# A change to a kernel

A Trainium2 kernel in raw Bass. Each change is traced through the code before it is run; then its result is given, and at the end why.

## The inputs

From the reference program:

~~~python
D_MODEL = 1024
BATCH = 1
SEQ = 512
DEPTH = 1
CTX_LEN = 256
GRID_W = 64
HEAD_DIM = 128
N_HEADS_GDN = 4
N_HEADS_RET = 4
W_GDN = N_HEADS_GDN * HEAD_DIM
W_RET = N_HEADS_RET * HEAD_DIM
MIX_WIDTH = W_GDN + W_RET
IN_COLS = 4 * W_GDN + 4 * N_HEADS_GDN + 4 * W_RET
CONV_K = 5
CHUNK = 64
D_FF = ((8 * D_MODEL + 3 * 256 - 1) // (3 * 256)) * 256
ROPE_THETA = 10000.0
ROPE_SEQ_PAIRS = 16
ROPE_ROW_PAIRS = 24
ROPE_COL_PAIRS = 24
HALF = HEAD_DIM // 2
NORM_EPS = 1e-6
DEPTH_2 = 2
D_CONV = D_MODEL
CONV_GROUPS = 8
SHORT_CONV_K = 3
D_RNN = D_MODEL
RNN_HEADS = 4
RNN_HEAD_DIM = D_RNN // RNN_HEADS
RNN_CONV_K = 4
LRU_C = 8.0
N_BRANCH = 2
D_FF_2 = 2816
D_IN = 3 * D_CONV + 2 * D_RNN + N_BRANCH * D_MODEL
SPLITS = (D_CONV, 2 * D_CONV, 3 * D_CONV, 3 * D_CONV + D_RNN, 3 * D_CONV + 2 * D_RNN)
ALPHA = (2.0 * DEPTH_2) ** 0.25
BETA = (8.0 * DEPTH_2) ** -0.25
LN_EPS = 1e-5
_drawn_inputs = setup_inputs
def setup_inputs(seed=0):
    out = dict(first_inputs(seed))
    for name, value in second_inputs(seed + 1).items():
        if name != "x":
            out[name + "_2"] = value
    return out
def setup_inputs(seed=0):
    import zlib
    import numpy as np
    out = dict(_drawn_inputs(seed))
    spreads = {}
    factors = {'gdn_norm_g': 3.252,
     'ret_norm_g': 2.932,
     'b_merge_2': 4.31,
     'rc_b_2': 3.503,
     'rg_b_2': 6.706}
    for name, (base, spread) in spreads.items():
        noise = np.random.default_rng([zlib.crc32(name.encode()), seed]).standard_normal(out[name].shape)
        drawn = base * np.exp(spread * noise) if base else spread * noise
        out[name] = jnp.asarray(drawn.astype(out[name].dtype))
    for name, factor in factors.items():
        out[name] = (out[name] * factor).astype(out[name].dtype)
    return out
~~~

## The kernel

This version passes the check below. Parts that the changes do not touch are left out, as marked.

~~~python
from contextlib import ExitStack, contextmanager
import numpy as np
import concourse.bass as bass
from concourse import mybir
F32 = mybir.dt.float32
F32R = mybir.dt.float32r
U8 = mybir.dt.uint8
ALU = mybir.AluOpType
ACT = mybir.ActivationFunctionType
P = 128
D = 1024
KT = D // P
CTX, LAT = 256, 512
TOK = CTX + LAT
H = 4
NC = TOK // P
NCC = CTX // P
FF = 2816
FT = FF // P
# ... lines 20 to 25 left out
HSCALE = float(P) ** -0.5
TILES = 8
SLOTS, RAW = 4, 2
N_PROJ = 7 * H + 1 + H
N_B1 = N_PROJ + KT + 2 * FT + FT
N_LAYER = 2 * 3 * FT + 3 * KT + 5 * H + 4 * KT + KT
# ... lines 32 to 34 left out
ADA_M = 6 * KT
# ... lines 36 to 41 left out
C_COND, C_ADAB, C_GMIX, C_GFFN = _cols(2 * KT), _cols(ADA_M), _cols(KT), _cols(KT)
C_CONV, C_GDNG, C_RETG, C_FING = _cols(12 * 5), _cols(1), _cols(1), _cols(KT)
C_DTB, C_ALOG, C_RETL = _cols(8), _cols(8), _cols(8)
C_UP, C_DOWN = _cols(1), _cols(1)
C_LAY = _o
L_SC, L_RC, L_RCB, L_RGB, L_BM, L_LNG, L_LNB, L_AP, L_C8, L_N8 = 0, 24, 56, 64, 80, 96, 120, 144, 152, 160
L_W = 168
C_W = C_LAY + LAYERS * L_W
# ... lines 50 to 57 stand in the diff
    @property
    def now(self):
        return self.base + self.k
@contextmanager
def rounds(engine, count, *pers):
    starts = [(t.base, t.k) for t, _ in pers]
    with engine.Fori(0, count) as i:
        for t, n in pers:
            t.base, t.k = i * n + (t.base + t.k), 0
        yield i
        for t, n in pers:
            assert t.k == n, (t.k, n)
    for (t, n), (base, k) in zip(pers, starts):
        t.base, t.k = base, k + count * n
def f32(ap):
    return ap.bitcast(F32)
def build(nc, x_in, stream, ada, params, consts, masks, rope, out, upto=99):
    ctx = ExitStack()
    with ctx:
        base = 16512
        KB = 1024
# ... lines 79 to 81 left out
        acts = at("acts", 0, [P, 34, 2, LAT], F32R)
# ... lines 83 to 104 left out
        XO = 136 * KB
        X = at("X", XO, [P, KT, LAT])
        big = [at(f"big{i}", XO + i * 3104, [P, 776]) for i in range(5)]
        WO = XO + 16 * KB
        w_hi = at("w_hi", WO, [P, SLOTS, TILES, P], F32R)
        w_lo = at("w_lo", WO + 16 * KB, [P, SLOTS, TILES, P], F32R)
        raw = at("raw", WO + 32 * KB, [P, RAW, TILES, P])
        MO = WO + 40 * KB
        ident = at("ident", MO, [P, P])
        ones = at("ones", MO + 512, [P, P])
# ... lines 115 to 123 left out
        epsc = at("epsc", so + 64 + 8 * ADA_M + 192, [P, 8])
        to = (so + 64 + 8 * ADA_M + 224 + 31) // 32 * 32
        tmp = [at(f"tmp{i}", to + i * 2 * KB, [P, LAT]) for i in range(4)]
# ... lines 127 to 133 left out
        ps = [ctx.enter_context(nc.psum_tensor(f"ps{i}", [P, 512], F32)) for i in range(8)]
        pair = lambda j: (acts[:, j, 0, :], acts[:, j, 1, :])
        def sem(name):
            return ctx.enter_context(nc.semaphore(name))
# ... lines 138 to 156 left out
        s_done = sem("done")
        s_dve = sem("dve")
# ... lines 159 to 175 left out
        s_hg = sem("hg")
        s_hh = sem("hh")
        s_hhi = sem("hhi")
        s_hi = sem("hi")
        s_hid = sem("hid")
        s_hm2 = sem("hm2")
        s_hread = sem("hread")
# ... lines 183 to 190 left out
        s_lo = sem("lo")
        s_m2 = sem("m2")
        s_merge = sem("merge")
        s_mg = sem("mg")
        s_mh = sem("mh")
        s_mlo = sem("mlo")
        s_mod = sem("mod")
        s_msq = sem("msq")
        s_na = [sem(f"na{d}") for d in range(2)]
        s_nwT = [sem(f"nwT{d}") for d in range(2)]
        s_out = sem("out")
        s_pre = sem("pre")
        s_pread = sem("pread")
        s_prm = sem("prm")
        s_prod = sem("prod")
        s_qadd = sem("qadd")
# ... lines 207 to 221 left out
        s_sig = sem("sig")
        s_sil = sem("sil")
        s_silu = sem("silu")
        s_spa = sem("spa")
        s_sq = sem("sq")
        s_sqadd = sem("sqadd")
        s_sqx = sem("sqx")
        s_ss = sem("ss")
        s_stat = sem("stat")
        s_std = sem("std")
        s_std0 = sem("std0")
        s_turn = sem("turn")
        s_turned = sem("turned")
        s_var = sem("var")
        s_vn = [sem(f"vn{d}") for d in range(2)]
        s_vp = [sem(f"vp{d}") for d in range(2)]
        s_wT = [sem(f"wT{d}") for d in range(2)]
        s_xc = sem("xc")
        s_xcf = sem("xcf")
        s_xch = sem("xch")
        s_xhi = sem("xhi")
        s_xin = sem("xin")
        s_xlo = sem("xlo")
        s_xn = sem("xn")
        s_xr = sem("xr")
        s_xres = sem("xres")
        s_y = sem("y")
        s_ya = sem("ya")
        s_yaf = sem("yaf")
        s_yah = sem("yah")
        s_yb = sem("yb")
# ... lines 253 to 255 left out
        items = [(kind, h) for kind in ("k", "v", "rk", "rq", "q", "z", "rg") for h in range(H)] + [("ab", 0)]
        WHOLE, CONV, NORMED, ROPED = ("k", "v", "rk", "ab"), ("k", "v", "q"), ("k", "q"), ("rk", "rq")
        count = lambda kinds: [sum(k in kinds for k, _ in items[:i + 1]) for i in range(len(items))]
        n_aux, n_c, n_conv = count(NORMED + ROPED), count(CONV + ROPED), count(CONV)
        n_last_rope = max(i for i, (k, _) in enumerate(items) if k in ROPED)
        pbuf = lambda j: big[j % 2]
        cbuf = lambda j: big[2 + j % 2]
        turned = [(kind, c) for kind in ("k", "v", "rk") for c in range(NC)]
        order = (list(range(NC)), list(range(NCC))[::-1] + list(range(NCC, NC))[::-1])
        DOWN = (4, 5, 6, 7, 0, 1, 2, 3)
        mats = tmp[3][:, :].rearrange("p (a n) -> p a n", a=4)
        block = ctx.enter_context(nc.Block())
        @block.sync
        def _(sp):
            sp.dma_start(prm[:, :], params).then_inc(s_prm, 16)
            sp.dma_start(xin[:, :, :], x_in).then_inc(s_xin, 16)
            def load_ada(g):
                if g >= ADA_GROUPS:
                    sp.wait_ge(s_ada_done, ADA_GROUP * (g - ADA_GROUPS + 1))
# ... lines 275 to 280 left out
            sp.dma_start(tmp[3][:, :], consts[:, 5 * P:9 * P]).then_inc(s_rm4, 16)
            sp.dma_start(ident[:, :], consts[:, 0:P]).then_inc(s_cst, 16)
            sp.dma_start(ones[:, :], consts[:, P:2 * P]).then_inc(s_cst, 16)
# ... lines 284 to 287 left out
            def load_chunk(n, slot):
                sp.dma_start(raw[:, slot, :, :].rearrange("p k n -> p (k n)"),
                             stream[bass.ds(n, 1), :, :].rearrange("a p n -> (a p) n")).then_inc(s_raw[slot], 16)
# ... lines 291 to 296 left out
            with rounds(sp, body, (split, RAW)) as i:
                for s in range(RAW):
                    sp.wait_ge(s_lo, split.up())
                    load_chunk(i * RAW + RAW + s, s)
            for n in range(RAW + body * RAW, N_STREAM):
                sp.wait_ge(s_lo, split.up())
                load_chunk(n, n % RAW)
        @block.gpsimd
        def _(pool):
            hi = Tally()
            def low_part(slot):
                pool.wait_ge(s_hi, hi.up())
                nc.gpsimd.tensor_tensor(w_lo[:, slot, :, :], raw[:, slot % RAW, :, :],
                                        f32(w_hi[:, slot, :, :]), ALU.subtract).then_inc(s_lo, 1)
# ... lines 311 to 316 left out
        def _(pe):
            mm = nc.tensor.matmul
            slot = [0]
            n_hi, n_lo = Tally(), Tally()
            def chunk(outs):
                s = slot[0] % SLOTS
                slot[0] += 1
                pe.wait_ge(s_hi, n_hi.up())
                for k in range(TILES):
                    for o, xh, xl, start, stop in outs(k):
                        mm(o, w_hi[:, s, k, :], xh, start=start, stop=False, skip_group_check=True)
                        mm(o, w_hi[:, s, k, :], xl, start=False, stop=False, skip_group_check=True)
                pe.wait_ge(s_lo, n_lo.up())
                for k in range(TILES):
                    for o, xh, xl, start, stop in outs(k):
                        last = mm(o, w_lo[:, s, k, :], xh, start=False, stop=stop, skip_group_check=True)
                last.then_inc(s_done, 1)
# ... lines 334 to 347 left out
            for i, (kind, h) in enumerate(items + [(None, 0)] * 2):
# ... lines 349 to 361 left out
                if i >= 2:
                    kind, h = items[i - 2]
                    j = i - 2
                    if kind in NORMED + ROPED:
# ... lines 366 to 369 left out
                        src = cbuf(j) if kind in NORMED else pbuf(j)
# ... lines 371 to 387 left out
            for q in range(H):
# ... lines 389 to 392 left out
                for t in range(NC):
                    for kk in range(2):
# ... lines 395 to 397 left out
                        xh, xl = (h1[:, k, a, t * P:(t + 1) * P] for a in range(2))
# ... lines 399 to 409 left out
            for j, (src, c) in enumerate(turned):
# ... lines 411 to 414 left out
                src = {"k": kT, "v": vfm, "rk": rkT}[src]
# ... lines 416 to 551 left out
            for j in range(2 * H):
                if j == 0:
                    pe.wait_ge(s_go[0], 4)
                    pe.wait_ge(s_go[1], 4)
                if j >= 2:
                    pe.wait_ge(s_hread, j - 1)
                pe.wait_ge(s_hsq, j + 1)
# ... lines 559 to 586 stand in the diff
                        acts[:, 8 + k, 1, :] if isinstance(k, int) else acts[:, bass.ds(k + 8, 1), 1, :]
                    pe.wait_ge(s_hid, n_hid.up())
                    pe.wait_ge(s_hi, n_hi.up())
                    for i, m in enumerate(seq):
                        if a and i == 4:
                            pe.wait_ge(s_prod, n_prod.now + 2)
# ... lines 593 to 631 stand in the diff
                    if h == 0:
                        pe.wait_ge(s_ya, n_mix["ya"].now)
                    if h:
                        pe.wait_ge(s_gelu, n_mix["gate"].up(2))
                    for j in range(4):
                        chunk(x_outs(ps[j]))
                    if h:
                        pe.wait_ge(s_sig, n_mix["half"].up())
                    pe.wait_ge(s_xc, n_mix["xc"].up(2))
                    def gates(t):
                        g, m, k = t // 4, (t // 2) % 2, t % 2
                        return [(ps[4 + 2 * g + m][:, :], *pair(32 + k), k == 0, k == 1)]
                    chunk(gates)
                n_mix["gate"].up(2)
                n_mix["half"].up(1)
                banks_read = (n_mix["gate"].now, n_mix["half"].now)
                ready = n_mix["yb"].up(KT)
                with rounds(pe, 4, (n_hi, 8), (n_lo, 8), (n_mix["merge"], 2)):
                    for j in range(2):
                        if j == 0:
                            pe.wait_ge(s_ya, n_mix["ya"].now)
                            pe.wait_ge(s_yb, ready)
                            pe.wait_ge(s_gelu, banks_read[0])
                            pe.wait_ge(s_sig, banks_read[1])
                        pe.wait_ge(s_merge, n_mix["merge"].up())
                        b = 4 * j
                        chunk(lambda k: [(ps[b][:, :], *pair(8 + k), k == 0, k == KT - 1)])
# ... lines 659 to 669 stand in the diff
            A = nc.scalar.activation
            step = Tally()
            def link(ins):
                ins.then_inc(s_act, 1)
                act.wait_ge(s_act, step.up())
            slot = [0]
            loaded, used = [Tally(), Tally()], Tally()
            def hi_part():
                s = slot[0] % SLOTS
                slot[0] += 1
                act.wait_ge(s_raw[s % RAW], loaded[s % RAW].up(16))
                A(w_hi[:, s, :, :], raw[:, s % RAW, :, :], ACT.Copy).then_inc(s_hi, 1)
            def done():
                act.wait_ge(s_done, used.up())
                hi_part()
            chunks = lambda n: ((used, n), (loaded[0], 8 * n), (loaded[1], 8 * n))
# ... lines 686 to 688 left out
            for k in range(KT):
                if k >= 2:
                    act.wait_ge(s_sqadd, k - 1)
                A(big[k % 2][:, 0:TOK], xin[:, k, :], ACT.Square).then_inc(s_sq, 1)
# ... lines 693 to 695 left out
            A(big[3][:, CTX:TOK], ps[1][:, :], ACT.Sqrt, scale=1.0 / D, bias=epsc[:, 0:1]).then_inc(s_std0, 1)
# ... lines 697 to 702 left out
            for i in range(n + 2):
# ... lines 704 to 743 left out
                if 0 <= j < n and items[j][0] in CONV:
                    kind, h = items[j]
                    act.wait_ge(s_cdone, n_c[j])
                    dst, c = {"k": kT, "q": qT, "v": vfm}[kind], cbuf(j)
# ... lines 748 to 813 left out
            for s in range(NC):
                both = [(d, order[d][s], 4 * d, gt[d]) for d in range(2)]
                for d, c, b, t in both:
                    act.wait_ge(s_dm[d], s + 1)
                    A(t[0][:, :, :], t[0][:, :, :], ACT.Exp).then_inc(s_e[d], 1)
                    if c >= NCC:
                        if s > NCC:
                            act.wait_ge(s_god[d], s - NCC)
                        A(t[6][:, :, :].rearrange("p h n -> p (h n)"), ps[b][:, :], ACT.Exp).then_inc(s_eg[d], 1)
# ... lines 823 to 838 left out
                for d, c, b, t in both:
                    act.wait_ge(s_wT[d], s + 1)
                    A(t[7][:, :, :].rearrange("p h n -> p (h n)"), ps[b][:, :], ACT.Copy,
                      scale=-1.0).then_inc(s_nwT[d], 1)
# ... lines 843 to 846 left out
            act.dma_start(X[:, :, :], x_in[:, :, CTX:TOK]).then_inc(s_xres, 16)
            for j in range(2 * H):
                src = (ogdn if j < H else oret)[:, j % H, :]
                if j >= 2:
                    act.wait_ge(s_hss, j - 1)
                A(tmp[j % 2][:, :], src, ACT.Square).then_inc(s_hsq, 1)
# ... lines 853 to 856 left out
                if j < H:
                    A(tmp[2][:, :], a[:, :], ACT.Sqrt, scale=1.0 / P, bias=epsc[:, 0:1]).then_inc(s_hstd, 1)
                else:
                    A(tmp[2][:, :], b[:, :], ACT.Square, scale=1.0 / P).then_inc(s_hm2, 1)
                    act.wait_ge(s_hvar, j - H + 1)
                    A(tmp[2][:, :], tmp[2][:, :], ACT.Sqrt, bias=epsc[:, 0:1]).then_inc(s_hstd, 1)
                act.wait_ge(s_yf, j + 1)
                A(acts[:, j, 0, :], tmp[3][:, :], ACT.Copy).then_inc(s_yh, 1)
# ... lines 865 to 870 stand in the diff
                        act.wait_ge(s_qadd, qadd.up())
                    A(tmp[i % 2][:, :], X[:, k, :], ACT.Square).then_inc(s_sqx, 1)
                qadd.up(2)
                act.wait_ge(s_stat, stat.up())
# ... lines 875 to 883 stand in the diff
                      ACT.Copy).then_inc(s_xhi, 1)
            def ffn():
                with rounds(act, FT // 2, *chunks(4), (prod, 2)) as i:
                    for j in range(2):
                        done()
                        A(tmp[0][:, :], ps[2 * j][:, :], ACT.Silu).then_inc(s_silu, 1)
                        done()
                        act.wait_ge(s_prod, 2 + prod.up())
                        A(acts[:, bass.ds(i * 2 + (8 + j), 1), 0, :], tmp[1][:, :], ACT.Copy).then_inc(s_hh, 1)
                with rounds(act, FT // SLOTS, *chunks(SLOTS)):
                    for _ in range(SLOTS):
                        done()
                for _ in range(FT % SLOTS):
                    done()
            for m in range(KT):
                done()
            norm(range(KT), mean=False, keep=True)
            ffn()
            norm(DOWN, mean=False)
            if upto < 5:
# ... lines 904 to 910 stand in the diff
                for f in range(KT):
                    b = 3 * (f % 2)
                    done()
                    A(mt[0][:, 0:LAT], ps[b][:, :], ACT.Copy).then_inc(s_cs, 1)
                    done()
                    done()
                    act.wait_ge(s_yaf, yaf.up())
                    A(acts[:, 8 + f, 0, :], mt[3][:, 0:LAT], ACT.Copy).then_inc(s_yah, 1)
                def rows(h, j):
                    done()
                    A(mt[j][:, 3:LAT + 3], ps[j][:, :], ACT.Copy).then_inc(s_xr, 1)
                def split_rows():
                    for j in range(2):
                        act.wait_ge(s_xcf, xcf.up())
                        A(acts[:, 32 + j, 0, :], mt[2 + j][:, 0:LAT], ACT.Copy).then_inc(s_xch, 1)
                def split_h(h):
                    for j in range(2):
                        act.wait_ge(s_hg, hg.up())
                        A(acts[:, 16 + 2 * h + j, 0, :], mt[4 + j][:, 0:LAT], ACT.Copy).then_inc(s_ybh, 1)
                def roots():
                    act.wait_ge(s_m2, m2.up())
                    for j in range(2):
                        A(mt[8 + j][:, 0:LAT], mt[8 + j][:, 0:LAT], ACT.Sqrt).then_inc(s_root, 1)
                for h in range(H):
# ... lines 935 to 939 left out
                    for j in range(2):
# ... lines 941 to 943 left out
                        if h:
                            act.wait_ge(s_yb, yb.up())
                        A(mt[4 + j][:, 0:LAT], ps[2 + j][:, :], ACT.Gelu_apprx_tanh).then_inc(s_gelu, 1)
                    done()
                    for j in range(2):
                        f = 2 * h + j
                        A(mt[6 + j][:, 0:LAT], ps[4 + j][:, :], ACT.Sigmoid, bias=lay[:, L_RGB + f:L_RGB + f + 1])
                        last = A(mt[8 + j][:, 0:LAT], ps[6 + j][:, :], ACT.Sigmoid,
                                 bias=lay[:, L_RGB + KT + f:L_RGB + KT + f + 1])
                    last.then_inc(s_sig, 1)
                    act.wait_ge(s_sig, sig.up())
                    for j in range(2):
                        f = 2 * h + j
                        A(mt[10 + j][:, 0:LAT], mt[8 + j][:, 0:LAT], ACT.Exp, scale=lay[:, L_C8 + f:L_C8 + f + 1])
                        A(mt[12 + j][:, 0:LAT], mt[8 + j][:, 0:LAT], ACT.Tanh,
                          scale=lay[:, L_N8 + f:L_N8 + f + 1]).then_inc(s_ath, 1)
                roots()
                split_h(H - 1)
                yb.up(2)
                with rounds(act, 4, *chunks(8), (merge, 2)) as i:
                    for j in range(2):
                        b, m = 4 * j, i * 2 + j
                        done()
                        done()
                        A(tmp[0][:, :], ps[b + 1][:, :], ACT.Sigmoid,
                          bias=lay[:, bass.ds(m + L_BM, 1)]).then_inc(s_mg, 1)
                        done()
                        done()
                        A(tmp[1][:, :], ps[b + 3][:, :], ACT.Sigmoid,
                          bias=lay[:, bass.ds(m + (L_BM + KT), 1)]).then_inc(s_mg, 1)
                        act.wait_ge(s_merge, 2 + merge.up())
                        A(acts[:, bass.ds(m + 24, 1), 0, :], tmp[2][:, :], ACT.Copy).then_inc(s_mh, 1)
                for _ in range(KT):
                    done()
                norm(range(KT))
                ffn()
                norm(DOWN)
            act.dma_start(out, X[:, :, :]).then_inc(s_res, 16)
            act.wait_ge(s_res, 16)
        @block.vector
        def _(dve):
            V = nc.vector
            TT, TS, STT, CP = V.tensor_tensor, V.tensor_scalar, V.scalar_tensor_tensor, V.tensor_copy
            step = Tally()
            def link(ins):
                ins.then_inc(s_dve, 1)
                dve.wait_ge(s_dve, step.up())
            flat = lambda t: t[:, :, :].rearrange("p h n -> p (h n)")
            for j, v in ((0, EPS), (1, P * EPS), (2, 0.0), (3, 0.0), (4, LN_EPS)):
                last = V.memset(epsc[:, j:j + 1], v)
# ... lines 994 to 999 stand in the diff
            for k in range(KT):
                dve.wait_ge(s_sq, k + 1)
                if k == 0:
                    CP(acc[:, 0:TOK], big[0][:, 0:TOK]).then_inc(s_sqadd, 1)
                else:
                    dve.wait_ge(s_sqadd, k)
                    TT(acc[:, 0:TOK], acc[:, 0:TOK], big[k % 2][:, 0:TOK], ALU.add).then_inc(s_sqadd, 1)
            dve.wait_ge(s_sqadd, KT)
            dve.sem_inc(s_acc, 1)
# ... lines 1009 to 1017 left out
            dve.sem_inc(s_mod, 1)
            for k in range(KT):
# ... lines 1020 to 1022 left out
                TS(b[:, CTX:TOK], xin[:, k, CTX:TOK], coef[:, 0, k:k + 1], mod[:, k, 0:1], ALU.mult,
                   ALU.add).then_inc(s_hval, 1)
                dve.wait_ge(s_hhi, k + 1)
                TT(h1[:, k, 1, :], b[:, 0:TOK], f32(h1[:, k, 0, :]), ALU.subtract).then_inc(s_h1, 1)
            n = len(items)
            for i in range(n + 2):
                if i < n and items[i][0] in CONV + ROPED:
# ... lines 1030 to 1046 left out
                    else:
                        if n_c[i] == 2 * H + 1:
                            dve.wait_ge(s_rope, 16)
                        dst, o, m = (rkT, 0, TOK) if kind == "rk" else (rqT, 2 * TOK, LAT)
                        TT(dst[:, h, :], b[:, 0:m], rope_sb[:, o:o + m], ALU.mult).then_inc(s_cdone, 1)
# ... lines 1052 to 1054 left out
                if j >= 0 and items[j][0] in NORMED:
                    kind, h = items[j]
                    dst, m = (kT, TOK) if kind == "k" else (qT, LAT)
# ... lines 1058 to 1060 left out
                if j >= 0 and items[j][0] in ROPED:
# ... lines 1062 to 1064 left out
                    if kind == "rk":
                        TT(c[:, 0:CTX], ps[5][:, 0:CTX], rope_sb[:, TOK:TOK + CTX], ALU.mult)
                        TT(c[:, CTX:TOK], ps[4][:, :], rope_sb[:, TOK + CTX:2 * TOK], ALU.mult).then_inc(s_aux_read, 1)
                        dst, m = rkT, TOK
                    else:
                        TT(c[:, 0:LAT], ps[4][:, :], rope_sb[:, 2 * TOK + LAT:], ALU.mult).then_inc(s_aux_read, 1)
                        dst, m = rqT, LAT
# ... lines 1072 to 1120 left out
            for j, (src, c) in enumerate(turned):
                dve.wait_ge(s_turn, j + 1)
                dst = {"k": ktok, "v": vtok, "rk": rktok}[src]
# ... lines 1124 to 1157 left out
            def merge(dst, d, rows, lev, src):
# ... lines 1159 to 1216 left out
            for j in range(2 * H):
                src = (ogdn if j < H else oret)[:, j % H, :]
# ... lines 1219 to 1221 left out
                if j >= H:
                    dve.wait_ge(s_hm2, j - H + 1)
                    STT(tmp[2][:, :], a[:, :], 1.0 / P, tmp[2][:, :], ALU.mult, ALU.subtract).then_inc(s_hvar, 1)
                    dve.wait_ge(s_hvar, j - H + 1)
                    link(STT(src, b[:, :], -1.0 / P, src, ALU.mult, ALU.add))
                dve.wait_ge(s_hstd, j + 1)
                link(V.reciprocal(tmp[2][:, :], tmp[2][:, :]))
                link(TT(src, src, tmp[2][:, :], ALU.mult))
                dve.sem_inc(s_hread, 1)
                STT(tmp[3][:, :], src, gn, z, ALU.mult, ALU.mult).then_inc(s_yf, 1)
                dve.wait_ge(s_yf, j + 1)
# ... lines 1233 to 1239 stand in the diff
                for i, k in enumerate([*seq, None]):
                    if k is not None:
                        ready(i)
                        residual(k).then_inc(s_pre, 1)
                        pre.up()
                    if i == 1:
                        dve.wait_ge(s_sqx, sqx.up())
                        CP(q, tmp[0][:, :]).then_inc(s_qadd, 1)
                        qadd.up()
                    elif i > 1:
                        dve.wait_ge(s_sqx, sqx.up())
                        dve.wait_ge(s_qadd, qadd.now)
# ... lines 1252 to 1280 stand in the diff
                if i < KT - 1:
                    dve.wait_ge(s_out, out_t.up())
                else:
                    dve.wait_ge(s_done, done.up())
            def hidden():
                with rounds(dve, FT // 2, (done, 4), (silu, 2), (prod, 2), (hh, 2), (hid, 2)) as i:
                    for j in range(2):
                        dve.wait_ge(s_hid, hid.now)
                        dve.wait_ge(s_silu, silu.up())
                        dve.wait_ge(s_done, done.up(2))
                        TT(tmp[1][:, :], tmp[0][:, :], ps[2 * j + 1][:, :], ALU.mult).then_inc(s_prod, 1)
                        dve.wait_ge(s_prod, 2 + prod.up())
                        dve.wait_ge(s_hh, hh.up())
                        TT(acts[:, bass.ds(i * 2 + (8 + j), 1), 1, :], tmp[1][:, :],
                           f32(acts[:, bass.ds(i * 2 + (8 + j), 1), 0, :]), ALU.subtract).then_inc(s_hid, 1)
                        hid.up()
                done.up(FT - 1)
            def modulated(part):
                return lambda k: STT(X[:, k, :], ps[k][:, :], mod[:, KT * part + k, 0:1], X[:, k, :],
                                     ALU.mult, ALU.add)
            done.up(N_PROJ)
            dve.wait_ge(s_xres, 16)
            norm(range(KT), modulated(2), chunk_ready, mean=False, keep=True,
                 g=lambda k: coef[:, 2, k:k + 1], b=lambda k: mod[:, 3 * KT + k, 0:1])
            hidden()
            norm(DOWN, modulated(5), down_ready, mean=False, g=lambda k: prm[:, C_FING + k:C_FING + k + 1])
# ... lines 1307 to 1313 stand in the diff
                       (gelu, KT), (yaf, KT), (xcf, KT), (m2, H), (hg, KT), (merged, KT), (ya, KT), (mlo, KT), (hid, 44),
                       (xlo, 24), (step, LAYER_STEPS)]
            def scaled_x():
                dve.wait_ge(s_xlo, xlo.now)
                for k in range(KT):
                    last = TS(X[:, k, :], X[:, k, :], ALPHA, None, ALU.mult)
                last.then_inc(s_dve, 1)
                step.up()
            def ln(j):
                c = lambda base: (lambda k: lay[:, base + KT * j + k:base + KT * j + k + 1])
                return dict(g=c(L_LNG), b=c(L_LNB))
            half = lambda k: STT(X[:, k, :], ps[k][:, :], 0.5, X[:, k, :], ALU.mult, ALU.add)
            whole = lambda k: TT(X[:, k, :], X[:, k, :], ps[k][:, :], ALU.add)
            with rounds(dve, LAYERS, *tallies) as l:
# ... lines 1328 to 1334 left out
                for f in range(KT):
                    b = 3 * (f % 2)
                    dve.wait_ge(s_cs, cs.up())
                    dve.wait_ge(s_done, done.up(2))
# ... lines 1339 to 1343 left out
                    dve.wait_ge(s_done, done.up())
                    dve.wait_ge(s_ya, ya.now)
                    TT(mt[3][:, 0:LAT], y, ps[b + 2][:, :], ALU.mult).then_inc(s_yaf, 1)
                    dve.wait_ge(s_yaf, yaf.up())
                    dve.wait_ge(s_yah, yah.up())
                    TT(acts[:, 8 + f, 1, :], mt[3][:, 0:LAT], f32(acts[:, 8 + f, 0, :]), ALU.subtract).then_inc(s_ya, 1)
# ... lines 1350 to 1353 left out
                for h in range(H + 1):
# ... lines 1355 to 1390 left out
                    if h < H:
# ... lines 1392 to 1402 left out
                        dve.wait_ge(s_m2, m2.up())
                done.up(5 * H)
                with rounds(dve, 4, (done, 8), (mg, 4), (merged, 2), (mh, 2), (mlo, 2), (step, 4)) as i:
                    for j in range(2):
# ... lines 1407 to 1410 left out
                        dve.wait_ge(s_done, done.up(4))
                        link(TT(tmp[1][:, :], tmp[1][:, :], ps[b + 2][:, :], ALU.mult))
                        dve.wait_ge(s_mlo, mlo.now)
                        TT(tmp[2][:, :], tmp[0][:, :], tmp[1][:, :], ALU.add).then_inc(s_merge, 1)
                        dve.wait_ge(s_merge, 2 + merged.up())
                        dve.wait_ge(s_mh, mh.up())
                        p = i * 2 + (24 + j)
                        TT(acts[:, bass.ds(p, 1), 1, :], tmp[2][:, :], f32(acts[:, bass.ds(p, 1), 0, :]),
                           ALU.subtract).then_inc(s_mlo, 1)
# ... lines 1420 to 1426 left out
def _tiles(w):
    k, m = w.shape
    return w.reshape(k // P, P, m // P, P).transpose(2, 1, 0, 3).reshape(m // P, P, -1)
# ... lines 1430 to 1433 left out
def _stream(a):
    out = np.zeros((N_STREAM, P, TILES * P), np.float32)
    at = [0]
    def put(chunks):
        n = len(chunks)
        out[at[0]:at[0] + n] = chunks
        at[0] += n
    def put_ffn(w1, w2):
        n = w1.shape[1] // 2
        put(np.stack([_tiles(w1[:, :n]), _tiles(w1[:, n:])], 1).reshape(2 * FT, P, -1))
        put(_rows(w2))
    w = a["w_in"][0]
    W = H * P
    for c in (W, 2 * W, 4 * W + 16 + W, 4 * W + 16, 0, 3 * W, 4 * W + 16 + 3 * W):
        put(_tiles(w[:, c:c + W]))
    gates = np.zeros((D, P), np.float32)
    gates[:, 0:16] = w[:, 4 * W:4 * W + 16]
    put(_tiles(gates))
    rv = w[:, 4 * W + 16 + 2 * W:4 * W + 16 + 3 * W]
    put(rv.reshape(4, 2, P, W).transpose(0, 2, 1, 3).reshape(4, P, -1))
    put(_tiles(a["w_out"][0]))
    put_ffn(a["w_ffn_in"][0], a["w_ffn_out"][0])
    for l in range(LAYERS):
        put_ffn(a["ffn_w1_2"][l, 0], a["ffn_w2_2"][l, 0])
        b, c, v, xr, yr, ga, gb = (_tiles(a["w_in_2"][l][:, i * D:(i + 1) * D]) for i in range(7))
        put(np.stack([c, v, b], 1).reshape(3 * KT, P, -1))
        for h in range(H):
            put(xr[2 * h:2 * h + 2])
            put(yr[2 * h:2 * h + 2])
            g = a["rg_w_2"][l][:, h].reshape(2, 2, P, 2, P)
            put(g.transpose(2, 0, 3, 1, 4).reshape(1, P, -1))
        put(np.stack([_tiles(a["w_out_conv_2"][l]), ga, _tiles(a["w_out_rnn_2"][l]), gb], 1).reshape(4 * KT, P, -1))
        put(_tiles(a["w_o_2"][l]))
        put_ffn(a["ffn_w1_2"][l, 1], a["ffn_w2_2"][l, 1])
    assert at[0] == N_CHUNKS
    return out
def _params(a):
    p = np.zeros((P, C_W), np.float32)
    def put(at, v):
        p[:, at:at + v.shape[1]] = v
# ... lines 1474 to 1491 left out
def _constants():
# ... lines 1493 to 1498 left out
    row = np.broadcast_to(i[None, :] + 1.0, (P, P)).astype(np.float32)
# ... lines 1500 to 1517 left out
    scale = np.float32(HSCALE)
# ... lines 1519 to 1544 left out
~~~

## The check

Each version is built for the chip and then run in the instruction-level simulator with its race detector on. The run must end, and the outputs must be finite and agree with the reference within bounds. A version can fail by a data race, a semaphore race, a deadlock, NaN or inf, wrong values, a read of memory that it has not written, or a refusal by the build. The simulator fills memory that was never written with NaN and refuses most reads of bytes that still belong to an earlier tile.

## Change 1, to the kernel above

~~~diff
--- before.py
+++ after.py
@@ -50,8 +50,8 @@
 LAYER_STEPS = 157
 N_SP = NC * 8 + 8 + LAYERS * KT
 class Tally:
-    def __init__(self):
-        self.base, self.k = 0, 0
+    def __init__(self, start=0):
+        self.base, self.k = start, 0
     def up(self, n=1):
         self.k += n
         return self.base + self.k
@@ -559,28 +559,52 @@
                 src = ogdn if j < H else oret
                 mm(ps[2 * (j % 2)][:, :], ones[:, :], tmp[j % 2][:, :], start=True, stop=True)
                 mm(ps[2 * (j % 2) + 1][:, :], ones[:, :], src[:, j % H, :], start=True, stop=True).then_inc(s_hss, 1)
-            n_pre, n_q, n_x, n_prod, n_hid = Tally(), Tally(), Tally(), Tally(), Tally()
+            n_pre, n_q, n_x, n_prod, n_hid = Tally(), Tally(), Tally(), Tally(), Tally(1)
             def x_outs(bank, wait=None):
                 return lambda k: [(bank[:, :], *pair(k), k == 0, k == KT - 1)]
-            def norm_sums(seq, mean=True):
-                for i, k in enumerate(seq):
-                    pe.wait_ge(s_pre, n_pre.up())
-                    if mean:
-                        mm(ps[seq[0]][:, :], ones[:, :], X[:, k, :], start=(i == 0), stop=(i == KT - 1),
-                           skip_group_check=True)
+            def opening(banks, ready, first=0):
+                slots = [(slot[0] + j) % SLOTS for j in range(SLOTS)]
+                slot[0] += SLOTS
+                pe.wait_ge(s_hi, n_hi.up(SLOTS))
+                pe.wait_ge(s_lo, n_lo.up(SLOTS))
+                def tile(j, k):
+                    xh, xl = pair(first + k)
+                    o, s = ps[banks[j]][:, :], slots[j]
+                    mm(o, w_hi[:, s, k, :], xh, start=(k == 0), stop=False, skip_group_check=True)
+                    mm(o, w_hi[:, s, k, :], xl, start=False, stop=False, skip_group_check=True)
+                    return mm(o, w_lo[:, s, k, :], xh, start=False, stop=(k == KT - 1), skip_group_check=True)
+                for k in range(KT - 2):
+                    ready()
+                    for j in range(SLOTS):
+                        tile(j, k)
+                for j in range(SLOTS):
+                    for k in (KT - 2, KT - 1):
+                        if j == 0:
+                            ready()
+                        last = tile(j, k)
+                    last.then_inc(s_done, 1)
+            def x_ready():
+                pe.wait_ge(s_xlo, n_x.up())
+            def normed(seq, product, mean=True):
+                for i in range(KT + 2):
+                    if i < KT:
+                        product(i, seq[i])
+                    if i >= 2:
+                        pe.wait_ge(s_pre, n_pre.up())
+                        if mean:
+                            mm(ps[seq[0]][:, :], ones[:, :], X[:, seq[i - 2], :], start=(i == 2),
+                               stop=(i == KT + 1), skip_group_check=True)
                 pe.wait_ge(s_qadd, n_q.up(KT))
                 mm(ps[seq[1]][:, :], ones[:, :], tmp[2][:, :], start=True, stop=True).then_inc(s_stat, 1)
             def ffn(mean=True):
-                ready = n_x.up(KT)
-                with rounds(pe, FT // 2, (n_hi, 4), (n_lo, 4), (n_prod, 2)):
+                pe.wait_ge(s_prod, n_prod.up(2))
+                opening((0, 1, 2, 3), x_ready)
+                with rounds(pe, FT // 2 - 1, (n_hi, 4), (n_lo, 4), (n_prod, 2)):
                     for j in range(2):
-                        if j == 0:
-                            pe.wait_ge(s_xlo, ready)
                         pe.wait_ge(s_prod, n_prod.up())
                         chunk(x_outs(ps[2 * j]))
                         chunk(x_outs(ps[2 * j + 1]))
-                first = [True]
-                def down(k, seq, a, b, tiles=False):
+                def down(k, seq, a):
                     s = slot[0] % SLOTS
                     slot[0] += 1
                     hh, hl = acts[:, 8 + k, 0, :] if isinstance(k, int) else acts[:, bass.ds(k + 8, 1), 0, :], \
@@ -593,39 +617,58 @@
                         mm(ps[m][:, :], w_hi[:, s, m, :], hh, start=a, stop=False, skip_group_check=True)
                         mm(ps[m][:, :], w_hi[:, s, m, :], hl, start=False, stop=False, skip_group_check=True)
                     pe.wait_ge(s_lo, n_lo.up())
-                    for i, m in enumerate(seq):
-                        last = mm(ps[m][:, :], w_lo[:, s, m, :], hh, start=False, stop=b, skip_group_check=True)
-                        if b and i < KT - 1:
-                            last.then_inc(s_out, 1)
+                    for m in seq:
+                        last = mm(ps[m][:, :], w_lo[:, s, m, :], hh, start=False, stop=False, skip_group_check=True)
                     last.then_inc(s_done, 1)
                 seq = DOWN
-                down(0, seq, True, False)
-                down(1, seq, False, False)
+                down(0, seq, True)
+                down(1, seq, False)
                 with rounds(pe, 4, (n_hi, 4), (n_lo, 4), (n_hid, 4)) as i:
                     for j in range(4):
-                        down(i * 4 + (2 + j), seq, False, False)
-                for k in range(18, FT):
-                    down(k, seq, False, k == FT - 1)
-                norm_sums(seq, mean)
-            pe.wait_ge(s_y, KT)
-            for m in range(KT):
-                chunk(x_outs(ps[m]))
-            norm_sums(range(KT), mean=False)
+                        down(i * 4 + (2 + j), seq, False)
+                for k in range(18, FT - 2):
+                    down(k, seq, False)
+                slots = [(slot[0] + j) % SLOTS for j in range(2)]
+                slot[0] += 2
+                pe.wait_ge(s_hid, n_hid.up(2))
+                pe.wait_ge(s_hi, n_hi.up(2))
+                pe.wait_ge(s_lo, n_lo.up(2))
+                def product(i, m):
+                    for j, s in enumerate(slots):
+                        hh, hl = pair(8 + FT - 2 + j)
+                        mm(ps[m][:, :], w_hi[:, s, m, :], hh, start=False, stop=False, skip_group_check=True)
+                        mm(ps[m][:, :], w_hi[:, s, m, :], hl, start=False, stop=False, skip_group_check=True)
+                        last = mm(ps[m][:, :], w_lo[:, s, m, :], hh, start=False, stop=(j == 1),
+                                  skip_group_check=True)
+                    if i < KT - 1:
+                        last.then_inc(s_out, 1)
+                    else:
+                        last.then_inc(s_done, 2)
+                normed(seq, product, mean)
+            n_y = Tally()
+            def product(i, m):
+                if i == 0:
+                    opening((0, 1, 2, 3), lambda: pe.wait_ge(s_y, n_y.up()))
+                elif i >= SLOTS:
+                    chunk(x_outs(ps[m]))
+            pe.wait_ge(s_y, 2 * H - 1)
+            normed(range(KT), product, mean=False)
             ffn(mean=False)
             if upto < 5:
                 return
-            n_mix = {q: Tally() for q in ("ya", "xc", "yb", "merge", "half", "gate")}
+            n_mix = {q: Tally() for q in ("xc", "yb", "merge", "half", "gate")}
+            n_mix["ya"], n_mix["mlo"] = Tally(1), Tally(1)
             tallies = [(n_hi, N_LAYER), (n_lo, N_LAYER), (n_pre, 24), (n_q, 24), (n_x, 24), (n_prod, 44),
                        (n_hid, 44), (n_mix["ya"], KT), (n_mix["xc"], KT), (n_mix["yb"], KT),
-                       (n_mix["merge"], KT), (n_mix["half"], H), (n_mix["gate"], KT)]
+                       (n_mix["merge"], KT), (n_mix["half"], H), (n_mix["gate"], KT), (n_mix["mlo"], KT)]
             with rounds(pe, LAYERS, *tallies):
                 ffn()
-                pe.wait_ge(s_xlo, n_x.up(KT))
-                for f in range(KT):
+                opening((0, 1, 2, 3), x_ready)
+                for f in range(1, KT):
                     b = 3 * (f % 2)
                     if f >= 2:
                         pe.wait_ge(s_ya, n_mix["ya"].up())
-                    for j in range(3):
+                    for j in range(f == 1, 3):
                         chunk(x_outs(ps[b + j]))
                 n_mix["ya"].up(2)
                 for h in range(H):
@@ -659,11 +702,13 @@
                         chunk(x_outs(ps[b + 1]))
                         chunk(lambda k: [(ps[b + 2][:, :], *pair(16 + k), k == 0, k == KT - 1)])
                         chunk(x_outs(ps[b + 3]))
-                pe.wait_ge(s_merge, n_mix["merge"].now + 2)
-                pe.wait_ge(s_mlo, n_mix["merge"].now)
-                for m in range(KT):
-                    chunk(lambda k: [(ps[m][:, :], *pair(24 + k), k == 0, k == KT - 1)])
-                norm_sums(range(KT))
+                pe.wait_ge(s_merge, n_mix["merge"].now + 1)
+                def product(i, m):
+                    if i == 0:
+                        opening((0, 1, 2, 3), lambda: pe.wait_ge(s_mlo, n_mix["mlo"].up()), first=24)
+                    elif i >= SLOTS:
+                        chunk(lambda k: [(ps[m][:, :], *pair(24 + k), k == 0, k == KT - 1)])
+                normed(range(KT), product)
                 ffn()
         @block.scalar
         def _(act):
@@ -865,6 +910,7 @@
             pre, qadd, xn = Tally(), Tally(), Tally()
             stat, var, prod = Tally(), Tally(), Tally()
             def norm(seq, mean=True, keep=False):
+                A(epsc[:, 7:8], epsc[:, 0:1], ACT.Ln)
                 for i, k in enumerate(seq):
                     act.wait_ge(s_pre, pre.up())
                     if i >= 2:
@@ -875,9 +921,10 @@
                 if mean:
                     A(tmp[0][:, :], ps[seq[0]][:, :], ACT.Square, scale=1.0 / D).then_inc(s_msq, 1)
                     act.wait_ge(s_var, var.up())
-                    A(tmp[1][:, :], tmp[1][:, :], ACT.Sqrt, bias=epsc[:, 4:5]).then_inc(s_std, 1)
+                    link(A(tmp[1][:, :], tmp[1][:, :], ACT.Ln, bias=epsc[:, 4:5]))
                 else:
-                    A(tmp[1][:, :], ps[seq[1]][:, :], ACT.Sqrt, scale=1.0 / D, bias=epsc[:, 0:1]).then_inc(s_std, 1)
+                    link(A(tmp[1][:, :], ps[seq[1]][:, :], ACT.Ln, scale=1.0 / D, bias=epsc[:, 0:1]))
+                A(tmp[1][:, :], tmp[1][:, :], ACT.Exp, scale=-0.5).then_inc(s_std, 1)
                 for k in range(KT):
                     act.wait_ge(s_xn, xn.up())
                     A(acts[:, k, 0, :], (tmp[2 + k % 2][:, :] if keep else X[:, k, :]),
@@ -904,7 +951,7 @@
                 return
             yaf, xcf, sig, m2, hg, yb, merge = (Tally() for _ in range(7))
             tallies = [*chunks(N_LAYER), (pre, 24), (qadd, 24), (xn, 24), (stat, 3), (var, 3), (prod, 44),
-                       (yaf, KT), (xcf, KT), (sig, H), (m2, H), (hg, KT), (yb, KT), (merge, KT)]
+                       (yaf, KT), (xcf, KT), (sig, H), (m2, H), (hg, KT), (yb, KT), (merge, KT), (step, 3)]
             with rounds(act, LAYERS, *tallies):
                 ffn()
                 norm(DOWN)
@@ -994,6 +1041,8 @@
             last.then_inc(s_eps, 1)
             dve.sem_inc(s_prod, 2)
             dve.sem_inc(s_merge, 2)
+            for free in (s_hid, s_ya, s_mlo):
+                dve.sem_inc(free, 1)
             dve.wait_ge(s_cst, 64)
             link(CP(lmask[:, :, :].rearrange("p a n -> p (a n)"), masks_in[:, :]))
             acc = big[2]
@@ -1233,7 +1282,8 @@
                 dve.wait_ge(s_yh, j + 1)
                 TT(acts[:, j, 1, :], tmp[3][:, :], f32(acts[:, j, 0, :]), ALU.subtract).then_inc(s_y, 1)
             done, sqx, stat, msq = Tally(), Tally(), Tally(), Tally()
-            std, xhi, silu, hh, out_t, prod, pre, qadd, xn, var, hid, xlo = (Tally() for _ in range(12))
+            std, xhi, silu, hh, out_t, prod, pre, qadd, xn, var, xlo = (Tally() for _ in range(11))
+            hid = Tally(1)
             def norm(seq, residual, ready, mean=True, g=None, b=None, keep=False):
                 q = tmp[2][:, :]
                 dve.wait_ge(s_dve, step.now)
@@ -1252,29 +1302,39 @@
                         TT(q, q, tmp[(i - 1) % 2][:, :], ALU.add).then_inc(s_qadd, 1)
                         qadd.up()
                 dve.wait_ge(s_stat, stat.up())
-                mb = ps[seq[0]][:, :]
+                r, nm = tmp[1][:, :], tmp[3][:, :]
                 if mean:
+                    TS(nm, ps[seq[0]][:, :], -1.0 / D, None, ALU.mult)
                     dve.wait_ge(s_msq, msq.up())
                     STT(tmp[1][:, :], ps[seq[1]][:, :], 1.0 / D, tmp[0][:, :], ALU.mult, ALU.subtract).then_inc(s_var, 1)
                     var.up()
                 dve.wait_ge(s_std, std.up())
+                dve.wait_ge(s_pre, pre.now)
                 if mean:
                     dve.wait_ge(s_var, var.now)
-                link(V.reciprocal(tmp[1][:, :], tmp[1][:, :]))
-                dve.wait_ge(s_pre, pre.now)
-                for k in range(KT):
-                    if keep and k:
-                        dve.wait_ge(s_xlo, xlo.now)
-                    dst = tmp[2 + k % 2][:, :] if keep else X[:, k, :]
-                    src = X[:, k, :]
-                    if mean:
-                        link(STT(X[:, k, :], mb, -1.0 / D, X[:, k, :], ALU.mult, ALU.add))
-                    link(TT(dst, src, tmp[1][:, :], ALU.mult))
-                    TS(dst, dst, g(k), b(k) if b else None, ALU.mult, *([ALU.add] if b else [])).then_inc(s_xn, 1)
-                    dve.wait_ge(s_xn, xn.up())
-                    dve.wait_ge(s_xhi, xhi.up())
-                    TT(acts[:, k, 1, :], dst, f32(acts[:, k, 0, :]), ALU.subtract).then_inc(s_xlo, 1)
-                    xlo.up()
+                    link(TT(nm, nm, r, ALU.mult))
+                row = lambda k: tmp[2 + k % 2][:, :] if keep else X[:, k, :]
+                for k in range(KT + 1):
+                    if k < KT:
+                        if keep and k > 1:
+                            dve.wait_ge(s_xlo, xlo.now)
+                        last = TT(row(k), X[:, k, :], r, ALU.mult)
+                    if k:
+                        if k < KT:
+                            last.then_inc(s_dve, 1)
+                        dve.wait_ge(s_xn, xn.now)
+                        dve.wait_ge(s_xhi, xhi.up())
+                        TT(acts[:, k - 1, 1, :], row(k - 1), f32(acts[:, k - 1, 0, :]), ALU.subtract).then_inc(s_xlo, 1)
+                        xlo.up()
+                    if k < KT:
+                        if k == 0:
+                            last.then_inc(s_dve, 1)
+                        dve.wait_ge(s_dve, step.up())
+                        if mean:
+                            link(TT(row(k), row(k), nm, ALU.add))
+                        TS(row(k), row(k), g(k), b(k) if b else None, ALU.mult,
+                           *([ALU.add] if b else [])).then_inc(s_xn, 1)
+                        xn.up()
             def chunk_ready(_):
                 dve.wait_ge(s_done, done.up())
             def down_ready(i):
@@ -1307,7 +1367,8 @@
             if upto < 5:
                 return
             cs, yah, xr, xch, ybh, sig, ath, root, mg, mh, gelu = (Tally() for _ in range(11))
-            yaf, xcf, m2, hg, merged, ya, mlo = (Tally() for _ in range(7))
+            yaf, xcf, m2, hg, merged = (Tally() for _ in range(5))
+            ya, mlo = Tally(1), Tally(1)
             tallies = [(done, N_LAYER), (sqx, 24), (stat, 3), (msq, 3), (std, 3), (xhi, 24), (silu, 44), (hh, 44),
                        (out_t, 14), (prod, 44), (pre, 24), (qadd, 24), (xn, 24), (var, 3), (cs, KT), (yah, KT),
                        (xr, KT), (xch, KT), (ybh, KT), (sig, H), (ath, KT), (root, KT), (mg, 2 * KT), (mh, KT),
~~~

### Trace

1. Hunks in order.
 - `Tally` gains a start value.
 - PE: `n_hid` starts at 1. `opening` runs four chunks over banks 0-3. `normed` interleaves products with waits on `s_pre`. `ffn` opens with `opening`, and its last two down chunks move into `product`, with `s_done` +2 at the end.
 - PE out-projection: waits `s_y` at 7, then runs `normed`. In the layers, `n_mix["ya"]` and `n_mix["mlo"]` start at 1; the conv part and the closing projection use `opening`.
 - ACT `norm`: an Ln into `epsc[:, 7:8]`, then Ln and Exp(-0.5) in place of Sqrt. `(step, 3)` is added.
 - DVE: increments of 1 on `s_hid`, `s_ya`, `s_mlo`. `norm` is rewritten with `nm` in `tmp[3]` and pipelined rows. `hid`, `ya`, `mlo` start at 1.

2. Do the link counts still match? ACT `norm` has one `link` on either branch, so three norms per layer make 3, which matches `(step, 3)`. DVE with mean: old 1 + 8*2 = 17. New: `link(TT(nm, nm, r, ...))` 1, plus per row one `step.up()` and one `link`, again 17. `LAYER_STEPS = 157` still holds.

3. Does `nm` in `tmp[3]` collide with the rows? `row(k)` is `tmp[2 + k % 2]` only under `keep`, and the `keep` call has `mean=False`, where `nm` is never written. Exp(-0.5*Ln(v)) is v to the power -1/2, so dropping the reciprocal is right in value.

4. Initial increments: `s_hid`, `s_ya` and `s_mlo` each receive 1 from DVE, and their printed tallies on PE and DVE start at 1. For `s_hid`, `down(0)` waits for 2, which is the first hidden tile. These agree.

5. Heads into `opening`. PE waits `pe.wait_ge(s_y, 2 * H - 1)`, that is 7, reached by the last TT of head j=6. Head j=7 has its sums in `ps[2 * (j % 2)]` = `ps[2]` and in `ps[3]`. `opening` writes banks 0-3, and its `ready` for k=0 asks for `s_y` 1 only. Has head 7 been read by then? DVE reads its `a` and `b` after the increment to 7: `STT(tmp[2][:, :], a[:, :], ...)` and then `STT(src, b[:, :], ...)`. The lines binding `a` and `b` are left out, but the PE lines place those sums only in banks 2 and 3. No printed wait orders `tile(2, 0)` after these reads; the old wait for `KT` = 8 did. The exposure is real. By time, six matmuls of 512 columns come before the first write to `ps[2]`, so the reads may well finish first.

6. Out-projection through `normed(range(KT), product, mean=False)`. The PE stream is:
 - i=0: `opening`, +4 on `s_done`. i=1: nothing.
 - i=2: no product, wait `s_pre` 1. i=3: wait `s_pre` 2.
 - i=4: chunk for bank 4, `s_done` +5 in all, then wait `s_pre` 3.
 - i=5, 6, 7: the chunks for banks 5, 6 and 7, each behind the preceding `s_pre` wait.
 The wait stands outside `if mean`, so it holds here too.

7. Who raises `s_pre` to 3? DVE `norm`: trip 0 does `ready`, `residual`, `s_pre` 1. Trip 1 does `ready`, `residual`, `s_pre` 2, and then `if i == 1: dve.wait_ge(s_sqx, sqx.up())`, a wait for 1. The third residual comes in trip 2, after that wait. So `s_pre` 3 needs `s_sqx` 1.

8. Who raises `s_sqx` to 1? ACT's `A(tmp[i % 2][:, :], X[:, k, :], ACT.Square).then_inc(s_sqx, 1)` inside `norm`. Ahead of that call in the ACT stream stands `for m in range(KT): done()`, and `done` is `act.wait_ge(s_done, used.up())`. Eight chunks of this projection must complete before ACT enters `norm`. Is `used` perhaps behind the real chunk number, giving slack? The following `ffn` does `done()` and then reads `ps[2 * j]` for Silu, so `used` must equal the chunk number there, and the eight calls cover exactly these chunks.

9. The circle: ACT waits for the sixth to eighth chunk; PE issues the sixth only after `s_pre` 3; DVE gives `s_pre` 3 only after `s_sqx` 1; ACT gives that only after the eighth chunk. With `s_done` at +5, ACT passes five `done()` calls and stops at the sixth. Weight supply does not alter this. The old code issued all eight chunks before `norm_sums`, so no circle existed. This one closes on every schedule.

10. Same shape in `ffn`. ACT makes 22 `done()` calls (5*4 + 2) before `norm(DOWN)`. The last two chunks signal only through `last.then_inc(s_done, 2)` at i=7. PE stops at i=4 on `s_pre` 3, DVE on `s_sqx`, ACT on the 21st call. The layer projection repeats the pattern.

11. A further place is the mean norm. DVE issues `TS(nm, ps[seq[0]][:, :], ...)` after `s_stat`, now before `dve.wait_ge(s_msq, ...)`, while ACT's Square reads the same bank after the same `s_stat`. The Trainium skill's PSUM page counts two engines reading one bank and quadrant at once as a collision. The first mean norm lies in the layers, beyond the stop of step 9.

12. Weighing. The wait circle at the first `normed` is certain on all schedules and rests wholly on printed lines. The unordered reuse of banks 2 and 3 lies slightly earlier in the program and could be reported as a data race instead; by time its reads likely finish first, and its operand bindings are left out. The read-read collision comes later. The forecast is a hang in the out-projection's norm, with a data race as the main alternative.

Verdict before the run: it deadlocks (chance of passing: 3 in 100).

### Result

The version failed with a data race.

~~~text
PsumBankConflict: PSUM bank conflict (core 0): Activation READ(ps3) and the earlier PE WRITE(ps3) both use PSUM bank 3, partitions 0-31, and nothing orders them: the earlier instruction is PE instruction #3007 and engine Activation is only synchronized with PE instructions through #2995.
Prior Instruction I-3838 :  PE Matmult out=[dt.float32@ps3_set:[[512, 128], [1, 512]]] in=[dt.float32r@acts_50_set:[[34816, 128], [1, 512]], dt.float32r@w_lo_81_set:[[4096, 128], [1, 128]]] start_tensor_calc=False stop_tensor_calc=False tile_size=(128, 128) tile_position=(0, 0) 
Current Instruction I-8656 : ACT Activation wait:S[hread]>=7 out=[dt.float32@tmp2_96_set:[[512, 128], [1, 512]]] in=[dt.float32@ps3_set:[[512, 128], [1, 512]], 0, 0.0078125, 0] func=ActivationFunctionType.Square  update:S[hm2]++1
~~~

## Trying a fix

Step 5 found it: PE #3007 is `opening`'s write to `ps3`, and the ACT Square is head 7's read, synchronized only through PE #2995. Waiting for `s_hread` 8 keeps the early start. Steps 9 to 11's wait circles and shared bank read are mended too.

~~~diff
--- before.py
+++ after.py
@@ -652,5 +652,5 @@
                 elif i >= SLOTS:
                     chunk(x_outs(ps[m]))
-            pe.wait_ge(s_y, 2 * H - 1)
+            pe.wait_ge(s_hread, 2 * H)
             normed(range(KT), product, mean=False)
             ffn(mean=False)
@@ -910,7 +910,9 @@
             pre, qadd, xn = Tally(), Tally(), Tally()
             stat, var, prod = Tally(), Tally(), Tally()
-            def norm(seq, mean=True, keep=False):
+            def norm(seq, mean=True, keep=False, held=FT % SLOTS):
                 A(epsc[:, 7:8], epsc[:, 0:1], ACT.Ln)
                 for i, k in enumerate(seq):
+                    if i >= KT - held:
+                        done()
                     act.wait_ge(s_pre, pre.up())
                     if i >= 2:
@@ -941,9 +943,5 @@
                     for _ in range(SLOTS):
                         done()
-                for _ in range(FT % SLOTS):
-                    done()
-            for m in range(KT):
-                done()
-            norm(range(KT), mean=False, keep=True)
+            norm(range(KT), mean=False, keep=True, held=KT)
             ffn()
             norm(DOWN, mean=False)
@@ -1021,7 +1019,5 @@
                         act.wait_ge(s_merge, 2 + merge.up())
                         A(acts[:, bass.ds(m + 24, 1), 0, :], tmp[2][:, :], ACT.Copy).then_inc(s_mh, 1)
-                for _ in range(KT):
-                    done()
-                norm(range(KT))
+                norm(range(KT), held=KT)
                 ffn()
                 norm(DOWN)
@@ -1305,6 +1301,6 @@
                 r, nm = tmp[1][:, :], tmp[3][:, :]
                 if mean:
+                    dve.wait_ge(s_msq, msq.up())
                     TS(nm, ps[seq[0]][:, :], -1.0 / D, None, ALU.mult)
-                    dve.wait_ge(s_msq, msq.up())
                     STT(tmp[1][:, :], ps[seq[1]][:, :], 1.0 / D, tmp[0][:, :], ALU.mult, ALU.subtract).then_inc(s_var, 1)
                     var.up()
~~~

`s_hread` 8 follows every read of head 7's banks, and `opening` still waits for each `s_y`. With the `done()` calls among the squares, the sixth to eighth chunks and the last two down chunks find the squares they need already issued; the totals stay 8 and 22. `TS` now follows ACT's read of its bank and precedes the `s_var` increment. The risk left is an unseen alias in a left-out line, or Ln and Exp accuracy; a pass is likelier than not. Chance of passing: 77 in 100.

The patched version passed the check.

The pass confirms that `s_hread` 8 orders head 7's bank reads before `opening`; it was not run on a chip. The patch cures the race and gives up the overlap of the first tiles with head 7's normalization, keeping that with its gating and split. The message shows head 7's `b` as `ps3`; that its `a` is `ps2` rests on a left-out binding. The `done()` and `TS` edits were not tested alone, so neither is proven separately.

## Why change 1 failed

The rule is the check's: two engines' accesses to one PSUM bank and quadrant need an order. The old wait for `s_y` at `KT` supplied it, since head 7's last increment follows its bank reads.

A chip is exposed too. The Trainium skill's PSUM page reports an error and wrong data for overlapping accesses to one bank and quadrant, and a late read would find projection sums written with `start=True`.

The trace in hindsight. Step 5 found the missing order, then discounted it: "the reads may well finish first". Six matmuls of lead time are no semaphore wait, and the check runs a race detector. The message even lists PE's write as the earlier of the two accesses, against the guess by time in steps 5 and 12. The step also named only DVE's reads, while ACT's printed `Square` of `b[:, :]` is the access that was caught. Step 12 ranked the hang first although it conceded that the bank reuse lies earlier. The hang needs PE to get past the opening, whose early tiles are already unordered against ACT's read.

The circle of steps 6 to 10 follows from the printed code, but no run showed it. The patched version lacks it: `norm` calls `done()` before each Square of a projection, and before the last two Squares of a down product.

Step 11's double read of `ps[seq[0]]` was not reached by the failing run either. In the patched version `TS` waits for `s_msq`, so ACT's read comes first.

To carry over. When a change lowers a wait so that matmuls start before the last producer step, list every engine that still accesses those PSUM banks and find a chain of waits that orders each access; one wait may cover several, as `s_hread` 8 covers ACT's read through `s_hm2`. A missing order is a race whatever the likely timing, and one whose two accesses both come before a certain hang ranks ahead of it.
